# A change to a kernel

A Trainium2 kernel in raw Bass. Each change is traced through the code before it is run; then its result is given, and at the end why.

## The inputs

From the reference program:

~~~python
D_MODEL = 1024
BATCH = 1
SEQ = 256
DEPTH = 2
CHUNK = 64
Q_BLOCK = 128
N_A_LAYERS = (DEPTH + 1) // 2
N_B_LAYERS = DEPTH - N_A_LAYERS
A_HEADS = 16
A_HEAD_DIM = D_MODEL // A_HEADS
B_HEADS = 16
NOPE_DIM = 64
ROPE_DIM = 32
V_DIM = 64
Q_RANK = 768
KV_RANK = 256
ROPE_THETA = 10000.0
N_EXPERTS = 16
N_GROUPS = 4
EXPERTS_PER_GROUP = N_EXPERTS // N_GROUPS
GROUP_SCORE_TOP = 2
TOP_K = 2
D_EXPERT = 512
EPS = 1e-6
DEPTH_2 = 4
N_MIXERS = 3
N_RET = (DEPTH_2 + 2) // 3
N_MOBA = (DEPTH_2 + 1) // 3
N_DIFF = DEPTH_2 // 3
RET_HEADS = 4
RET_DK = D_MODEL // RET_HEADS
RET_DV = 2 * RET_DK
RET_CHUNK = 128
ROPE_BASE = 10000.0
ATTN_HEADS = 16
HEAD_DIM = D_MODEL // ATTN_HEADS
MOBA_BLOCK = 256
MOBA_TOPK = 3
MOBA_Q_CHUNK = 16
DIFF_HEADS = ATTN_HEADS // 2
DIFF_V_DIM = 2 * HEAD_DIM
ATTN_Q_BLOCK = 128
REL_BUCKETS = 32
REL_MAX_EXACT = REL_BUCKETS // 2
REL_MAX_DISTANCE = 1024
D_FF = 4 * D_MODEL
NEG = -1e30
_drawn_inputs = setup_inputs
def setup_inputs(seed=0):
    out = dict(first_inputs(seed))
    for name, value in second_inputs(seed + 1).items():
        if name != "x":
            out[name + "_2"] = value
    return out
def setup_inputs(seed=0):
    import zlib
    import numpy as np
    out = dict(_drawn_inputs(seed))
    spreads = {}
    factors = {'b_norm_g': 8.0,
     'b_q_norm_g': 8.0,
     'moba_q_norm_2': 8.0,
     'moba_k_norm_2': 8.0,
     'diff_q_norm_2': 8.0,
     'diff_k_norm_2': 8.0,
     'diff_subln_2': 22.395}
    for name, (base, spread) in spreads.items():
        noise = np.random.default_rng([zlib.crc32(name.encode()), seed]).standard_normal(out[name].shape)
        drawn = base * np.exp(spread * noise) if base else spread * noise
        out[name] = __import__('jax').numpy.asarray(drawn.astype(out[name].dtype))
    for name, factor in factors.items():
        out[name] = (out[name] * factor).astype(out[name].dtype)
    return out
~~~

## The kernel

This version passes the check below. Parts that the changes do not touch are left out, as marked.

~~~python
from contextlib import ExitStack
import numpy as np
import concourse.bass as bass
from concourse import mybir
F32 = mybir.dt.float32
F32R = mybir.dt.float32r
I32 = mybir.dt.int32
ALU = mybir.AluOpType
ACT = mybir.ActivationFunctionType
X = mybir.AxisListType.X
P = 128
S = 256
TB = S // P
D = 1024
KD = D // P
HEADS = 16
HD = D // HEADS
NOPE, ROPE = 64, 32
# ... lines 19 to 21 left out
EXPERTS, GROUPS = 16, 4
# ... lines 23 to 26 left out
RH, RDK, RDV = 4, 256, 512
# ... lines 28 to 30 left out
RAW = 3
HIGH = 3
# ... lines 33 to 35 left out
PIECE = 2048
# ... lines 37 to 57 left out
    ident = np.eye(P, dtype=f)
# ... lines 59 to 61 left out
    decay = np.where(rel[:, None, :] >= 0,
                     np.exp(np.maximum(rel, 0).astype(f)[:, None, :] * lg[None, :, None]), f(0)).astype(f)
    decay = decay * f(RDK ** -0.5)
    inv = (f(10000.0) ** (-np.arange(0, RDK, 2, dtype=f) / f(RDK))).astype(f)
    ang = (inv[:, None] * np.arange(S, dtype=f)[None, :]).astype(f)
    half = ROPE // 2
# ... lines 68 to 87 left out
    def __init__(self, u, chunk=None, fill=None):
        self.u, self.chunk, self.fill = u, chunk, fill
class Plan:
# ... lines 91 to 93 left out
        self.streamed = []
        self.sizes = []
    def take(self, what, k=1):
        at = self.n.get(what, 0)
# ... lines 98 to 105 left out
    def proj(self, *what, size=PIECE):
# ... lines 107 to 109 left out
    def stat(self, cols, length):
        self.stats.append((cols, 1.0 / length))
# ... lines 112 to 125 stand in the diff
    n.uses = p.fills(2)
    n.high = p.take("high", 2)
    n.feed = 2 * p.n.get("chunk", 0) + (0 if held else HIGH)
    return n
def attention_plan(p, wo, packed=True, held=False):
# ... lines 131 to 138 left out
    a.oT = p.fills(2)
    a.high = p.take("high", 2)
    a.wo = [p.chunk("rows", wo, j) for j in range(2)]
    a.update = p.take("update")
    return a
# ... lines 144 to 150 stand in the diff
    m.unit_use = [Use(p.take("use")) for _ in range(UNITS)]
    m.first = p.take("gated", UNITS)
    m.acts = nth * UNITS
    m.halves, m.evals = {}, {}
    m.gate, m.up, m.down, m.units, m.starts, m.ends, m.needs, m.takes = [], [], [], [], [], [], [], []
# ... lines 156 to 159 left out
    for at, e in enumerate(order):
# ... lines 161 to 184 left out
    m.update = p.take("update")
    return m
def mlp_plan(p, layer):
    m = Phase()
    m.rel = None
    m.norm = norm_plan(p, p.n["update"], late=True)
    m.first, m.ready = p.take("gated", FF_PARTS), p.take("ready", FF_PARTS)
# ... lines 192 to 198 left out
    m.down.append(p.chunk("rows", ("w_down_2", layer), FF_PARTS - 1))
    m.update = p.take("update")
# ... lines 201 to 207 stand in the diff
    r.stat = [p.stat(TB, RDV) for _ in range(RH)]
    r.oT = p.fills(4)
    r.high = p.take("high", 4)
    r.wo = [p.chunk("rows", ("ret_w_out_2", j), c) for c in range(RH * RDV // 512)]
    r.update = p.take("update")
# ... lines 213 to 215 left out
    a.norm = norm_plan(p, p.n["update"], late=True)
    a.proj = [p.proj("tok", name + "_w_in_2", 0, c) for c in range(6)]
# ... lines 218 to 230 left out
    p.a_norm = norm_plan(p, 0)
    p.f_logit = p.fills(1)[0]
# ... lines 233 to 241 left out
    for i, at in enumerate(range(LIGHT * PER_GROUP, EXPERTS)):
        p.moe0.halves[at] = halves[5 * i:5 * i + 5]
    for at, k in zip((13, 14, 15), (3, 2, 2)):
# ... lines 245 to 258 left out
    p.uq = [p.proj("uq", j, size=3 * 512) for j in range(3)]
# ... lines 260 to 280 left out
def build(nc, w, table, out, rel_scratch):
    plan = make_plan()
    ctx = ExitStack()
    with ctx:
        def sb(name, shape, dt=F32):
            return ctx.enter_context(nc.sbuf_tensor(name, shape, dt))
        def sem(name):
            return ctx.enter_context(nc.semaphore(name))
        raw = sb("raw", [P, RAW, PIECE])
        w_high = sb("w_high", [P, HIGH, PIECE], F32R)
        w_low = sb("w_low", [P, HIGH, PIECE], F32R)
        x = sb("x", [P, TB, D])
        hT_high = sb("hT_high", [P, KD, S], F32R)
# ... lines 294 to 301 stand in the diff
        rotary = sb("rotary", [P, 2, S])
        small = sb("small", [P, ROPE // 2 + 3 * GROUPS + LIGHT + 2])
        cols = sb("cols", [P, 2 * P])
        mod = sb("mod", [P, 112])
# ... lines 306 to 310 left out
        gain = sb("gain", [P, KD])
        gain_b = sb("gain_b", [P, KD])
# ... lines 313 to 318 stand in the diff
        recip = sb("recip", [P, 2, 4])
        lam = sb("lam", [P, 8])
# ... lines 321 to 324 left out
        route = sb("route", [P, 10, TB * EXPERTS])
        group_order = sb("group_order", [P, GROUPS], I32)
        with nc.sbuf_tensor("rounded", [P, 19 * 1024], F32R) as rounded:
            pass
        work = sb("work", [P, 19 * 1024])
# ... lines 330 to 334 left out
        ident, upto_m = squares[:, 0:P], squares[:, P:2 * P]
# ... lines 336 to 340 left out
        xn = work[:, 0:2048].rearrange("p (b n) -> p b n", b=TB)
# ... lines 342 to 367 left out
        for name, at, k in (("out_a", 11264, 2), ("moe0", 16896, 4), ("out_b", 12288, 2), ("moe1", 12288, 2)):
# ... lines 369 to 371 left out
        SLOTS = LIGHT * WIN
        xn_low = rounded[:, 0:2048].rearrange("p (b n) -> p b n", b=TB)
        win_high = rounded[:, 4096:7168].rearrange("p (k t) -> p k t", k=KD)
        win_low = rounded[:, 7168:10240].rearrange("p (k t) -> p k t", k=KD)
        xn_high = rounded[:, 10240:12288].rearrange("p (b n) -> p b n", b=TB)
# ... lines 377 to 391 left out
        r_g = work[:, 8192:12288].rearrange("p (b n) -> p b n", b=TB)
        r_o = work[:, 12288:16384].rearrange("p (b n) -> p b n", b=TB)
# ... lines 394 to 396 left out
        decay = decay_area.rearrange("p (h t) -> p h t", h=RH)
        rows = work[:, 0:256]
        lam_in = work[:, 4096:4096 + 256]
# ... lines 400 to 405 stand in the diff
        MOD = {0: 0, "kv": 48, 1: 64}
        SH1, SC1, G1, SH2, SC2, G2 = (k * KD for k in range(6))
        pairs = [ctx.enter_context(nc.psum_tensor(f"pair{i}", [P, 1024], F32)) for i in range(2)]
        Y = ctx.enter_context(nc.psum_tensor("Y", [P, 2048], F32))
# ... lines 410 to 414 left out
        c_loaded = sem("c_loaded")
# ... lines 416 to 422 stand in the diff
        fill_done = sem("fill_done")
# ... lines 424 to 429 left out
        mod_step = sem("mod_step")
# ... lines 431 to 436 stand in the diff
        emptied = [sem(f"emptied{i}") for i in range(2)]
# ... lines 438 to 443 left out
        rs_ready = sem("rs_ready")
        scaled = sem("scaled")
        kept_ready = sem("kept_ready")
# ... lines 447 to 457 left out
        xn_high_made = sem("xn_high_made")
# ... lines 459 to 479 left out
        r_taken = sem("r_taken")
# ... lines 481 to 484 left out
        vchain = sem("vchain")
        achain = sem("achain")
# ... lines 487 to 494 stand in the diff
            if use.chunk is not None:
                wait_piece(eng, 2 * use.chunk + 1)
            else:
                eng.wait_ge(fill_done, use.fill + 1)
        def wait_emptied(eng, use):
            eng.wait_ge(emptied[use.u % 2], use.u // 2 + 1)
        def wait_free(eng, use):
# ... lines 502 to 505 left out
        def r_blocks(j):
            if j < 2:
                return hT_high[:, 4 * j:4 * j + 4, :], hT_low[:, 4 * j:4 * j + 4, :]
            return gated_high[:, j - 2], gated_low[:, j - 2]
# ... lines 510 to 523 left out
        def window(k, w):
            if w < LIGHT:
                return win_high[:, k, w * WIN:(w + 1) * WIN], win_low[:, k, w * WIN:(w + 1) * WIN]
            ws = slice((w - LIGHT) * WIN, (w - LIGHT + 1) * WIN)
            return hT_high[:, k, ws], hT_low[:, k, ws]
# ... lines 529 to 545 left out
        def tokpair(ap):
            return ap.rearrange("p (b n) -> p b n", b=TB)
        def row_blocks(name, r0, c0, at=None):
# ... lines 549 to 587 left out
        def _(sp):
# ... lines 589 to 608 left out
            def load(c, src, halves=(0, 1)):
                k = src.shape[1]
                for h in halves:
                    s = 2 * c + h
                    part = src[:, h * (k // 2):(h + 1) * (k // 2)]
                    if s >= RAW:
# ... lines 615 to 621 stand in the diff
            groups = [0] * GROUPS
            def load_experts(m):
                sp.wait_ge(updated, TB * m.norm.after)
                sp.dma_start(slots, table["slots"]).then_inc(slots_loaded, 16)
                sp.wait_ge(order_ready, m.nth + 1)
# ... lines 627 to 649 left out
        def _(pool):
# ... lines 651 to 707 left out
            for r in range(plan.final_stat + 1, len(plan.stats)):
                inverse_rms(r)
                if r == plan.mlp2.norm.stat:
                    pool.dma_start(decay_area, table["decay"]).then_inc(decay_loaded, 16)
        @block.tensor
        def _(pe):
            def high_piece(s, k, n):
# ... lines 715 to 722 stand in the diff
                ps = quads(pair(use)[:, :])
                wait_free(pe, use)
                half = KD // 2
                for j in range(2):
                    if j and other_half is not None:
# ... lines 728 to 741 stand in the diff
                            kk = j * half + k
                            last = nc.tensor.matmul(ps[:, f, :], low[:, k, f * P:(f + 1) * P], hT_high[:, kk, :],
                                                    start=False, stop=(kk == KD - 1 and f % 2 == 1))
                    last.then_inc(piece_done, 1)
            def token_product(use, k_blocks=KD, n=512, other_half=None):
                ps = tokpair(pair(use)[:, :])
                wait_free(pe, use)
                half = k_blocks // 2
                for j in range(2):
                    if j and other_half is not None:
# ... lines 752 to 764 stand in the diff
                            kk = j * half + k
# ... lines 766 to 782 stand in the diff
# ... lines 783 to 827 left out
            def transposes(use, src, k0, n=4, waits=None):
                ps = quads(pair(use)[:, :])
                wait_free(pe, use)
                for b in range(TB):
                    if waits is not None:
                        waits(b)
                    for k in range(n):
# ... lines 835 to 840 stand in the diff
                        pe.wait_ge(updated, TB * (n.after - 1) + b + 1)
                    else:
# ... lines 843 to 848 stand in the diff
                return n.uses[1]
# ... lines 850 to 888 left out
                def turn_round(n):
                    qb, at = n % 2, a.unit + n
                    pe.wait_ge(probs_ready, at + 1)
                    if at >= 1:
                        pe.wait_ge(pT_ready, at)
                    for i in range(4):
                        for kb in range(qb + 1):
                            last = nc.tensor.transpose(pT_ps[:, i, kb * P:(kb + 1) * P],
                                                       probs[:, n % 3, i, kb * P:(kb + 1) * P], ident)
                    last.then_inc(pT_done, 1)
# ... lines 899 to 943 left out
            def gather_tokens(m):
# ... lines 945 to 968 left out
                for w in range(LIGHT + 2):
                    for b in range(TB):
                        last = nc.tensor.matmul(pair(use)[:, 512 + 4 * w:512 + 4 * w + 4],
                                                sel[:, b, w * WIN:(w + 1) * WIN].bitcast(F32), share[:, b, :],
# ... lines 973 to 991 stand in the diff
                            last = nc.tensor.matmul(out(m, v), window(4 * h + k, w)[0], low[:, k, :],
# ... lines 993 to 1111 left out
            def retention(r):
# ... lines 1113 to 1131 left out
                def weigh(h):
                    wait_emptied(pe, r.scores[h])
                    if r.head + h >= 2:
                        pe.wait_ge(r_taken, r.head + h - 1)
                    o = tokpair(Y[:, (h % 2) * 1024:(h % 2 + 1) * 1024])
                    sT, vs = r_s[:, h % 2], slice(h * RDV, (h + 1) * RDV)
                    nc.tensor.matmul(o[:, 0, :], sT[:, 0:P], r_v[:, 0, vs], start=True, stop=True)
# ... lines 1139 to 1152 stand in the diff
            pe.wait_ge(rows_loaded, 16 * early)
            use = plan.columns
            nc.tensor.transpose(pair(use)[:, 0:P], rows[:, 0:P], ident)
            nc.tensor.transpose(pair(use)[:, P:2 * P], rows[:, P:2 * P], ident).then_inc(fill_done, 1)
            first_modulation(0)
            first_modulation(1)
# ... lines 1159 to 1167 stand in the diff
                if j == 0:
# ... lines 1169 to 1192 left out
            experts(plan.moe0)
# ... lines 1194 to 1199 stand in the diff
            for b in range(TB):
# ... lines 1201 to 1205 left out
            for use in plan.kv_up:
# ... lines 1207 to 1212 stand in the diff
            wait_emptied(pe, plan.cqT[1])
            for use in plan.uq:
# ... lines 1215 to 1244 left out
        def _(se):
            links, fed = [0], [0]
            def link(ins):
                links[0] += 1
# ... lines 1249 to 1268 stand in the diff
                    if n.after:
                        se.wait_ge(updated, TB * (n.after - 1) + b + 1)
                    else:
                        se.wait_ge(x_loaded, 16)
                squares_of([x[:, b, :] for b in range(TB)], [scratch[:, b, :] for b in range(TB)], n.stat, waits)
# ... lines 1274 to 1285 left out
            def norm(n, g, shift=None, tmp=xn_tmp):
                if n.late:
                    norm_high(n, g, shift)
                    norm_squares(n, tokpair(qT_area))
                else:
                    if not n.again:
                        norm_squares(n, xn)
                    norm_high(n, g, shift, tmp)
                feed(n.feed)
# ... lines 1295 to 1301 left out
            def high_of(dst, use, n, g=None):
                wait_full(se, use)
                ps = quads(pair(use)[:, :])
                if g is None:
                    last = nc.scalar.activation(dst, ps, ACT.Copy)
                else:
                    for k in range(n):
                        last = nc.scalar.activation(dst[:, k, :], ps[:, k, :], ACT.Identity, scale=g[:, k:k + 1])
                last.then_inc(hT_high_made, 1)
            def attention(a, dh, qT, q_scale=None, o_scale=None):
# ... lines 1312 to 1335 left out
                for j, use in enumerate(a.oT):
                    dst = hT_high[:, 4 * j:4 * j + 4, :]
                    wait_full(se, use)
                    src = quads(pair(use)[:, :])
                    if o_scale is None:
                        nc.scalar.activation(dst, src, ACT.Copy).then_inc(hT_high_made, 1)
                    else:
# ... lines 1343 to 1354 stand in the diff
                for j, use in enumerate(m.gather):
                    wait_full(se, use)
                    if j >= 2:
                        se.wait_ge(win_ready, 6 * m.nth + j - 1)
# ... lines 1359 to 1443 left out
            def retention(r, layer):
                norm(r.norm, cols[:, N1_G + layer * KD:N1_G + (layer + 1) * KD])
                feed(2 * r.proj[3].chunk + 5)
                for c in range(4):
                    use = r.proj[4 + c]
                    copy_chunk(r_v[:, :, c * 512:(c + 1) * 512], use, tokpair(pair(use)[:, :]))
                for c in range(4):
# ... lines 1451 to 1466 stand in the diff
            se.dma_start(c_act[:], w["c"].rearrange("o (k p) -> p (o k)", p=P), allow_slow_non_contiguous=True).then_inc(c_loaded, 16)
            for dst, src in small_loads:
                se.dma_start(dst, src, allow_slow_non_contiguous=True).then_inc(rows_loaded, 16)
            se.wait_ge(c_loaded, 16)
            nc.scalar.activation(c_act[:], c_act[:], ACT.Silu).then_inc(c_ready, 1)
            norm_squares(plan.a_norm, hT_high[:].rearrange("p (b k) t -> p b (k t)", b=TB))
            se.wait_ge(const_loaded, 16 * N_CONST)
# ... lines 1474 to 1479 stand in the diff
            link(nc.scalar.activation(logw[:], logw[:], ACT.Exp, scale=-1.0))
            nc.scalar.activation(logw[:], logw[:], ACT.Ln, bias=1.0).then_inc(softplus_ready, 1)
            def by_token(proj, between=None, kept=None):
                for j, use in enumerate(proj):
                    half, area = (j % 2) * 512, (q_area, k_area, v_area)[j // 2]
# ... lines 1485 to 1571 left out
        def _(ve):
            links, fed, sums = [0], [0], [0]
            V = nc.vector
            def link(ins):
                links[0] += 1
                ins.then_inc(vchain, 1)
                ve.wait_ge(vchain, links[0])
            def empties(use, ins):
# ... lines 1580 to 1586 stand in the diff
                while fed[0] < min(n, len(plan.sizes)):
                    low(fed[0])
                    fed[0] += 1
# ... lines 1590 to 1615 left out
            def gain_of(g, scale, out=gain):
                link(V.scalar_tensor_tensor(out[:], mod[:, scale:scale + KD], 1.0, cols[:, g:g + KD],
                                            ALU.add, ALU.mult))
            def low_of(dst_low, dst_high, use, index, n, g=None):
                ve.wait_ge(hT_high_made, index + 1)
                ps = quads(pair(use)[:, :])
                if g is None:
                    last = V.tensor_tensor(dst_low, ps, dst_high.bitcast(F32), ALU.subtract)
                else:
                    for k in range(n):
                        gk = g if g.shape[1] == 1 else g[:, k:k + 1]
                        last = V.scalar_tensor_tensor(dst_low[:, k, :], ps[:, k, :], gk,
                                                      dst_high[:, k, :].bitcast(F32), ALU.mult, ALU.subtract)
                empties(use, last)
            def scale_rows(n):
                ve.wait_ge(rs_ready, n.stat + 1)
                for b in range(TB):
                    V.tensor_scalar(xn[:, b, :], x[:, b, :], rs[:, n.stat % 2, b:b + 1], None,
                                    ALU.mult).then_inc(scaled, 1)
            def norm(n, g, shift=None, tmp=None):
                if n.after and not n.late and not n.again:
                    scale_rows(n)
                tmp = xn_tmp if tmp is None else tmp
                for j, use in enumerate(n.uses):
                    ks = slice(4 * j, 4 * j + 4)
                    if shift is None:
                        low_of(hT_low[:, ks, :], hT_high[:, ks, :], use, n.high + j, 4, g[:, ks])
                        continue
                    ve.wait_ge(hT_high_made, n.high + j + 1)
                    t = quads_of(tmp, j)
                    link(V.tensor_copy(hT_high[:, ks, :], t))
                    empties(use, V.tensor_tensor(hT_low[:, ks, :], t, hT_high[:, ks, :].bitcast(F32), ALU.subtract))
                feed(n.feed)
# ... lines 1649 to 1722 left out
            def routing(m):
                R = [route[:, k, :] for k in range(10)]
# ... lines 1725 to 1747 left out
                link(V.tensor_tensor(by_block(mark), by_block(mark), spread(descending, 1, TB), ALU.mult))
# ... lines 1749 to 1754 stand in the diff
                link(V.tensor_reduce(m1, fours(R[6]), X, ALU.max))
# ... lines 1756 to 1796 left out
            def gated_low_of(at):
                ve.wait_ge(gated_high_made, at + 1)
                V.tensor_tensor(gated_low[:, at % 2], prod[:], gated_high[:, at % 2].bitcast(F32),
# ... lines 1800 to 1809 stand in the diff
                    ve.wait_ge(tmp_made, 6 * m.nth + j + 1)
                    ks = slice(2 * j, 2 * j + 2)
                    empties(use, V.tensor_copy(win_high[:, ks, :], win_tmp[:, j % 2]))
                    wait_emptied(ve, use)
                    V.tensor_tensor(win_low[:, ks, :], win_tmp[:, j % 2], win_high[:, ks, :].bitcast(F32),
                                    ALU.subtract).then_inc(win_ready, 1)
# ... lines 1816 to 1947 left out
            def rotate(dst, use, c):
# ... lines 1949 to 1957 left out
                empties(use, V.tensor_tensor(d[:, :, 1, :], r_tmp[:, 0], r_tmp[:, 1], ALU.add))
# ... lines 1959 to 1994 stand in the diff
# ... lines 1995 to 2012 left out
            V.scalar_tensor_tensor(gain[:], mod[:, SC1:SC1 + KD], 1.0, cols[:, A_G:A_G + KD],
                                   ALU.add, ALU.mult).then_inc(first_gain, 1)
            norm(plan.a_norm, gain, SH1, v_area)
# ... lines 2016 to 2022 stand in the diff
# ... lines 2023 to 2192 left out
~~~

## The check

Each version is built for the chip and then run in the instruction-level simulator with its race detector on. The run must end, and the outputs must be finite and agree with the reference within bounds. A version can fail by a data race, a semaphore race, a deadlock, NaN or inf, wrong values, a read of memory that it has not written, or a refusal by the build. The simulator fills memory that was never written with NaN and refuses most reads of bytes that still belong to an earlier tile.

## Change 1, to the kernel above

~~~diff
--- before.py
+++ after.py
@@ -112,14 +112,14 @@
         return self.take("stat")
 class Phase:
     pass
-def norm_plan(p, after, late=False, again=False, held=False):
+def norm_plan(p, after, late=False, again=False, held=False, both=False):
     n = Phase()
     n.after, n.late, n.again = after, late, again
     if not again:
         n.stat = p.stat(TB, D)
     if again:
         n.scaled = p.n["scaled"] - 1
-    elif late:
+    elif late and not both:
         n.kept = p.take("kept")
     else:
         n.scaled = p.take("scaled")
@@ -144,7 +144,7 @@
 def experts_plan(p, layer, nth, order):
     m = Phase()
     m.nth, m.order = nth, order
-    m.norm = norm_plan(p, p.n["update"], held=True)
+    m.norm = norm_plan(p, p.n["update"], late=True, held=True, both=True)
     m.router, m.ranks = p.fills(2)
     m.gather = p.fills(KD // 2)
     m.places = p.fills(1)[0]
@@ -201,7 +201,7 @@
     return m
 def retention_plan(p, j):
     r = Phase()
-    r.norm = norm_plan(p, p.n["update"])
+    r.norm = norm_plan(p, p.n["update"], late=True)
     r.proj = [p.proj("cols" if c < 4 else "tok", "ret_w_in_2", j, c) for c in range(RET_IN // 512)]
     r.scores = p.fills(RH)
     r.head = p.take("head", RH)
@@ -294,8 +294,8 @@
         hT_low = sb("hT_low", [P, KD, S], F32R)
         gated_high = sb("gated_high", [P, 2, 4, S], F32R)
         gated_low = sb("gated_low", [P, 2, 4, S], F32R)
-        thin_high = sb("thin_high", [P, 2, KD, 16], F32R)
-        thin_low = sb("thin_low", [P, 2, KD, 16], F32R)
+        thin_parts = sb("thin_parts", [P, 2, KD, 2, 16], F32R)
+        shift_row = sb("shift_row", [P, EXPERTS])
         gates = sb("gates", [P, 2, D])
         squares = sb("squares", [P, 2 * P])
         masks = sb("masks", [P, 2 * S])
@@ -313,6 +313,8 @@
         ss = sb("ss", [P, 2, 32])
         rs = sb("rs", [P, 2, 32])
         rs_kept = sb("rs_kept", [P, TB])
+        rs_squared = sb("rs_squared", [P, TB])
+        head_rs = sb("head_rs", [P, 2, TB])
         minus_half = sb("minus_half", [P, 32])
         negmax = sb("negmax", [P, 3, 4])
         expsum = sb("expsum", [P, 3, 4])
@@ -400,6 +402,8 @@
         onehot = work[0:32, 4352:4352 + 256]
         rel_in = work[0:32, 4608:4608 + 16]
         rel_rows = work[0:16, 4624:4624 + 384]
+        thin_high, thin_low = thin_parts[:, :, :, 0, :], thin_parts[:, :, :, 1, :]
+        thin_sums = work[0:2 * EXPERTS, 2048:2048 + S]
         thin = route[:, 0:8, :].rearrange("p (i k) (j n) -> p i (k j) n", i=2, j=2)
         A_G, KV_G, B_G, FFN_G, N1_G, N2_G, C_IN, BQ_G, LAT_G = 0, 8, 16, 24, 40, 72, 104, 112, 118
         MOD_B = P
@@ -416,7 +420,7 @@
         const_loaded = sem("const_loaded")
         later_loaded = sem("later_loaded")
         x_loaded = sem("x_loaded")
-        raw_loaded = [sem(f"raw_loaded{i}") for i in range(RAW)]
+        raw_loaded = [[sem(f"raw_loaded{i}_{q}") for q in range(2)] for i in range(RAW)]
         high_ready = sem("high_ready")
         low_ready = sem("low_ready")
         piece_done = sem("piece_done")
@@ -431,6 +435,11 @@
         thin_high_made = sem("thin_high_made")
         thin_ready = sem("thin_ready")
         first_gain = sem("first_gain")
+        ffn_gain = sem("ffn_gain")
+        thin_summed = sem("thin_summed")
+        thin_copied = sem("thin_copied")
+        shift_done = sem("shift_done")
+        logits_ready = sem("logits_ready")
         gate_filled = sem("gate_filled")
         gate_taken = sem("gate_taken")
         y_added = sem("y_added")
@@ -487,8 +496,10 @@
         stored = sem("stored")
         def pair(use):
             return pairs[use.u % 2]
-        def wait_raw(eng, s):
-            eng.wait_ge(raw_loaded[s % RAW], 16 * (s // RAW + 1))
+        def cut_of(what, size):
+            return 2 * size // 3 if what[0] == "uq" else size // 2
+        def wait_raw(eng, s, q):
+            eng.wait_ge(raw_loaded[s % RAW][q], 16 * (s // RAW + 1))
         def wait_piece(eng, s):
             eng.wait_ge(piece_done, s + 1)
         def wait_full(eng, use):
@@ -615,7 +626,14 @@
                         sp.wait_ge(low_ready, s - RAW + 1)
                     kk, nn = part.shape[1], part.shape[2]
                     dst = raw[:, s % RAW, 0:kk * nn].rearrange("p (k n) -> p k n", k=kk)
-                    sp.dma_start(dst, part).then_inc(raw_loaded[s % RAW], 16)
+                    if kk > 1:
+                        k1 = (kk + 1) // 2
+                        quarters = [(dst[:, 0:k1], part[:, 0:k1]), (dst[:, k1:kk], part[:, k1:kk])]
+                    else:
+                        quarters = [(dst[:, :, 0:nn // 2], part[:, :, 0:nn // 2]),
+                                    (dst[:, :, nn // 2:nn], part[:, :, nn // 2:nn])]
+                    for q, (to, src_part) in enumerate(quarters):
+                        sp.dma_start(to, src_part).then_inc(raw_loaded[s % RAW][q], 16)
             def load_range(a, b):
                 for c in range(a, b):
                     load(c, source(plan.streamed[c]))
@@ -715,8 +733,8 @@
                 return w_high[:, s % HIGH, 0:k * n].rearrange("p (k n) -> p k n", k=k)
             def low_piece(s, k, n):
                 return w_low[:, s % HIGH, 0:k * n].rearrange("p (k n) -> p k n", k=k)
-            def wait_high(s):
-                pe.wait_ge(high_ready, s + 1)
+            def wait_high(s, q=1):
+                pe.wait_ge(high_ready, 2 * s + q + 1)
             def wait_low(s):
                 pe.wait_ge(low_ready, s + 1)
             def transposed_product(use, other_half=None):
@@ -728,14 +746,14 @@
                         wait_emptied(pe, other_half)
                     s = 2 * use.chunk + j
                     high, low = high_piece(s, half, 512), low_piece(s, half, 512)
-                    wait_high(s)
-                    for f in range(4):
-                        for k in range(half):
-                            kk = j * half + k
-                            nc.tensor.matmul(ps[:, f, :], high[:, k, f * P:(f + 1) * P], hT_high[:, kk, :],
-                                             start=(kk == 0 and f % 2 == 0), stop=False)
-                            nc.tensor.matmul(ps[:, f, :], high[:, k, f * P:(f + 1) * P], hT_low[:, kk, :],
-                                             start=False, stop=False)
+                    for f, k in [(f, k) for q in range(2) for f in range(4) for k in range(2 * q, 2 * q + 2)]:
+                        if f == 0 and k % 2 == 0:
+                            wait_high(s, k // 2)
+                        kk = j * half + k
+                        nc.tensor.matmul(ps[:, f, :], high[:, k, f * P:(f + 1) * P], hT_high[:, kk, :],
+                                         start=(kk == 0 and f % 2 == 0), stop=False)
+                        nc.tensor.matmul(ps[:, f, :], high[:, k, f * P:(f + 1) * P], hT_low[:, kk, :],
+                                         start=False, stop=False)
                     wait_low(s)
                     for f in range(4):
                         for k in range(half):
@@ -752,13 +770,16 @@
                         wait_emptied(pe, other_half)
                     s = 2 * use.chunk + j
                     high, low = high_piece(s, half, n), low_piece(s, half, n)
-                    wait_high(s)
-                    for b in range(TB):
+                    first = (half + 1) // 2 if half > 1 else half
+                    for b, k in [(b, k) for ks in (range(first), range(first, half)) for b in range(TB) for k in ks]:
                         bs = slice(b * P, (b + 1) * P)
-                        for k in range(half):
-                            kk = j * half + k
-                            nc.tensor.matmul(ps[:, b, 0:n], hT_high[:, kk, bs], high[:, k, :], start=(kk == 0), stop=False)
-                            nc.tensor.matmul(ps[:, b, 0:n], hT_low[:, kk, bs], high[:, k, :], start=False, stop=False)
+                        if b == 0 and k == 0:
+                            wait_high(s, 0 if half > 1 else 1)
+                        elif b == 0 and k == first:
+                            wait_high(s)
+                        kk = j * half + k
+                        nc.tensor.matmul(ps[:, b, 0:n], hT_high[:, kk, bs], high[:, k, :], start=(kk == 0), stop=False)
+                        nc.tensor.matmul(ps[:, b, 0:n], hT_low[:, kk, bs], high[:, k, :], start=False, stop=False)
                     wait_low(s)
                     for b in range(TB):
                         for k in range(half):
@@ -766,17 +787,30 @@
                             last = nc.tensor.matmul(ps[:, b, 0:n], hT_high[:, kk, b * P:(b + 1) * P], low[:, k, :],
                                                     start=False, stop=(kk == k_blocks - 1))
                     last.then_inc(piece_done, 1)
-            def thin_product(use, which):
+            def thin_product(use, which, nth, other_half):
                 wait_free(pe, use)
+                for k in range(KD):
+                    if k == KD // 2:
+                        wait_emptied(pe, other_half)
+                    both = thin_parts[:, which, k].rearrange("p i n -> p (i n)")
+                    nc.tensor.matmul(pair(use)[0:32, 0:S], both, hT_high[:, k, :], start=(k == 0), stop=False)
+                    last = nc.tensor.matmul(pair(use)[0:16, 0:S], thin_high[:, which, k, :], hT_low[:, k, :],
+                                            start=False, stop=(k == KD - 1))
+                last.then_inc(thin_summed, 1)
+                pe.wait_ge(thin_copied, nth + 1)
                 for b in range(TB):
-                    bs = slice(b * P, (b + 1) * P)
-                    ps = pair(use)[:, b * 16:(b + 1) * 16]
-                    for k in range(KD):
-                        nc.tensor.matmul(ps, hT_high[:, k, bs], thin_high[:, which, k, :], start=(k == 0), stop=False)
-                        nc.tensor.matmul(ps, hT_low[:, k, bs], thin_high[:, which, k, :], start=False, stop=False)
-                        last = nc.tensor.matmul(ps, hT_high[:, k, bs], thin_low[:, which, k, :],
-                                                start=False, stop=(k == KD - 1))
+                    ps, tokens = pair(use)[:, 512 + b * 16:512 + (b + 1) * 16], thin_sums[:, b * P:(b + 1) * P]
+                    nc.tensor.matmul(ps, tokens, ident[0:32, 0:16], start=True, stop=False)
+                    last = nc.tensor.matmul(ps, tokens, ident[0:32, 16:32], start=False, stop=True)
                 last.then_inc(fill_done, 1)
+            def shift_product(m):
+                for k in range(KD):
+                    at = MOD[m.nth] + SH2 + k
+                    shift = mod[:, at:at + 1].to_broadcast([P, P])
+                    nc.tensor.matmul(Y[:, 1536:1536 + EXPERTS], shift, thin_high[:, 1, k, :].bitcast(F32), start=(k == 0), stop=False)
+                    last = nc.tensor.matmul(Y[:, 1536:1536 + EXPERTS], shift, thin_low[:, 1, k, :].bitcast(F32),
+                                            start=False, stop=(k == KD - 1))
+                last.then_inc(shift_done, 1)
             def mod_product(m, out):
                 wait_mod(pe, m, 8)
                 for f in range(4):
@@ -835,6 +869,9 @@
                         last = nc.tensor.transpose(ps[:, k, b * P:(b + 1) * P],
                                                    src[:, b, (k0 + k) * P:(k0 + k + 1) * P], ident)
                 last.then_inc(fill_done, 1)
+            def keep_busy(n):
+                for _ in range(n):
+                    nc.tensor.matmul(Y[:, 0:P], ident, upto_m, start=True, stop=True)
             def norm(n, between=None):
                 def waits(b):
                     if n.late:
@@ -843,6 +880,8 @@
                         pe.wait_ge(scaled, TB * n.scaled + b + 1)
                 transposes(n.uses[0], x if n.late else xn, 0, waits=waits)
                 transposes(n.uses[1], x if n.late else xn, 4)
+                if n.after and not n.late:
+                    keep_busy(8)
                 if between is not None:
                     between()
                 wait_emptied(pe, n.uses[0])
@@ -973,19 +1012,22 @@
                                                 start=(b == 0), stop=(b == TB - 1))
                 last.then_inc(fill_done, 1)
             def experts(m):
-                wait_emptied(pe, norm(m.norm))
-                thin_product(m.router, 1)
+                other_half = norm(m.norm, lambda: shift_product(m))
+                thin_product(m.router, 1, m.nth + 1, other_half)
+                keep_busy(8)
                 place_tokens(m)
+                keep_busy(8)
                 gather_tokens(m)
                 def into_hidden(c, out, units, h):
                     s = 2 * c + h
                     high, low = high_piece(s, 4, 512), low_piece(s, 4, 512)
-                    wait_high(s)
-                    for v, w in units:
-                        for k in range(4):
-                            x_high, x_low = window(4 * h + k, w)
-                            nc.tensor.matmul(out(m, v), x_high, high[:, k, :], start=(h == 0 and k == 0), stop=False)
-                            nc.tensor.matmul(out(m, v), x_low, high[:, k, :], start=False, stop=False)
+                    for q in range(2):
+                        wait_high(s, q)
+                        for v, w in units:
+                            for k in range(2 * q, 2 * q + 2):
+                                x_high, x_low = window(4 * h + k, w)
+                                nc.tensor.matmul(out(m, v), x_high, high[:, k, :], start=(h == 0 and k == 0), stop=False)
+                                nc.tensor.matmul(out(m, v), x_low, high[:, k, :], start=False, stop=False)
                     wait_low(s)
                     for v, w in units:
                         for k in range(4):
@@ -1139,14 +1181,18 @@
                     nc.tensor.matmul(o[:, 1, :], sT[:, P:S], r_v[:, 0, vs], start=True, stop=False)
                     nc.tensor.matmul(o[:, 1, :], sT[:, S:S + P], r_v[:, 1, vs],
                                      start=False, stop=True).then_inc(r_pv_done, 1)
+                def turn_round(h):
+                    pe.wait_ge(r_taken, r.head + h + 1)
+                    transposes(r.oT[h], r_o, 4 * h)
                 scores(0)
                 for h in range(RH):
                     if h + 1 < RH:
                         scores(h + 1)
+                    if h >= 2:
+                        turn_round(h - 2)
                     weigh(h)
-                pe.wait_ge(r_taken, r.head + RH)
-                for j in range(4):
-                    transposes(r.oT[j], r_o, 4 * j)
+                turn_round(2)
+                turn_round(3)
                 for j in range(4):
                     wait_emptied(pe, r.oT[j])
                     down_product(r.wo[j], *r_blocks(j), j == 0, j == 3)
@@ -1159,9 +1205,9 @@
             def the_other_two():
                 first_modulation(2)
                 first_modulation(3)
-            wait_emptied(pe, norm(plan.a_norm, the_other_two))
+            other_half = norm(plan.a_norm, the_other_two)
             pe.wait_ge(thin_ready, 1)
-            thin_product(plan.f_logit, 0)
+            thin_product(plan.f_logit, 0, 0, other_half)
             for j in range(6):
                 token_product(plan.a_proj[j])
                 use, ones_m = plan.cum[j], ones_col.to_broadcast([P, P])
@@ -1194,6 +1240,7 @@
             for mod_use in plan.kv_mods:
                 modulation(mod_use)
             token_product(plan.kv_down, KD, KV_RANK + ROPE, norm(plan.kv_norm))
+            keep_busy(20)
             pe.wait_ge(latent_ready, 1)
             use = plan.ckvT
             wait_free(pe, use)
@@ -1207,6 +1254,7 @@
                 token_product(use, 2)
             token_product(plan.dq[0], other_half=norm(plan.b_norm))
             token_product(plan.dq[1], KD, 256)
+            keep_busy(20)
             pe.wait_ge(latent_ready, 2)
             transposes(plan.cqT[0], cq, 0)
             transposes(plan.cqT[1], cq, 4, 2)
@@ -1249,20 +1297,23 @@
                 ins.then_inc(achain, 1)
                 se.wait_ge(achain, links[0])
             def high(s):
-                n = plan.sizes[s]
-                wait_raw(se, s)
+                ends = (0, cut_of(plan.streamed[s // 2], plan.sizes[s]), plan.sizes[s])
                 if s >= HIGH:
                     wait_piece(se, s - HIGH)
-                nc.scalar.activation(w_high[:, s % HIGH, 0:n], raw[:, s % RAW, 0:n], ACT.Copy).then_inc(high_ready, 1)
+                for q in range(2):
+                    wait_raw(se, s, q)
+                    part = slice(ends[q], ends[q + 1])
+                    nc.scalar.activation(w_high[:, s % HIGH, part], raw[:, s % RAW, part], ACT.Copy).then_inc(high_ready, 1)
             def feed(n):
                 while fed[0] < min(n, len(plan.sizes)):
                     high(fed[0])
                     fed[0] += 1
-            def squares_of(src, dst, stat, waits=None):
+            def squares_of(src, dst, stat, waits=None, scales=None):
                 for b in range(TB):
                     if waits is not None:
                         waits(b)
-                    last = nc.scalar.activation(dst[b], src[b], ACT.Square, accum_out=ss[:, stat % 2, b:b + 1])
+                    scale = {} if scales is None else {"scale": scales[:, b:b + 1]}
+                    last = nc.scalar.activation(dst[b], src[b], ACT.Square, accum_out=ss[:, stat % 2, b:b + 1], **scale)
                 last.then_inc(squared, 1)
             def norm_squares(n, scratch):
                 def waits(b):
@@ -1343,12 +1394,17 @@
                         nc.scalar.activation(dst, src, ACT.Identity, scale=o_scale).then_inc(hT_high_made, 1)
                 feed(min(2 * a.wo[0] + 5, 2 * a.wo[1] + a.ahead))
                 feed(2 * a.wo[1] + a.ahead)
+            def copy_thin(use, nth):
+                se.wait_ge(thin_summed, nth + 1)
+                nc.scalar.activation(thin_sums, pair(use)[0:32, 0:S], ACT.Copy).then_inc(thin_copied, 1)
             def experts(m, layer):
-                norm(m.norm, gain, MOD[layer] + SH2)
+                se.wait_ge(ffn_gain, m.nth + 1)
+                norm(m.norm, gain)
+                copy_thin(m.router, m.nth + 1)
+                se.wait_ge(logits_ready, m.nth + 1)
+                nc.scalar.activation(route[:, 0, :], route[:, 0, :], ACT.Sigmoid).then_inc(emptied[m.router.u % 2], 1)
+                se.wait_ge(scaled, TB * (m.norm.scaled + 1))
                 nc.scalar.activation(xn_high, xn, ACT.Copy).then_inc(xn_high_made, 1)
-                wait_full(se, m.router)
-                nc.scalar.activation(route[:, 0, :], pair(m.router)[:, 0:TB * EXPERTS],
-                                     ACT.Sigmoid).then_inc(emptied[m.router.u % 2], 1)
                 def modulated_copy(dst, src, k):
                     at = MOD[layer] + SH2 + k
                     return nc.scalar.activation(dst, src, ACT.Identity, bias=mod[:, at:at + 1], scale=gain[:, k:k + 1])
@@ -1451,16 +1507,20 @@
                     use = r.proj[8 + c]
                     feed(2 * use.chunk + 4)
                     wait_full(se, use)
-                    nc.scalar.activation(r_g[:, :, c * 512:(c + 1) * 512], tokpair(pair(use)[:, :]),
-                                         ACT.Silu).then_inc(emptied[use.u % 2], 1)
+                    se.wait_ge(kept_ready, r.norm.kept + 1)
+                    for b in range(TB):
+                        last = nc.scalar.activation(r_g[:, b, c * 512:(c + 1) * 512], tokpair(pair(use)[:, :])[:, b, :],
+                                                    ACT.Silu, scale=rs_kept[:, b:b + 1])
+                    last.then_inc(emptied[use.u % 2], 1)
                     feed(2 * use.chunk + 5)
                 for h in range(RH):
                     se.wait_ge(r_pv_done, r.head + h + 1)
                     o = tokpair(Y[:, (h % 2) * 1024:(h % 2 + 1) * 1024])
                     squares_of([o[:, b, :] for b in range(TB)],
-                               [r_o[:, b, h * RDV:(h + 1) * RDV] for b in range(TB)], r.stat[h])
-                for j, use in enumerate(r.oT):
-                    high_of(r_blocks(j)[0], use, 4)
+                               [r_o[:, b, h * RDV:(h + 1) * RDV] for b in range(TB)], r.stat[h], scales=rs_kept)
+                    if h:
+                        high_of(r_blocks(h - 1)[0], r.oT[h - 1], 4)
+                high_of(r_blocks(3)[0], r.oT[3], 4)
                 for c in r.wo[:-1]:
                     feed(2 * c + 5)
                 feed(2 * r.wo[-1] + 4)
@@ -1474,6 +1534,7 @@
             nc.scalar.activation(thin_high[:, 0], thin[:, 0], ACT.Copy).then_inc(thin_high_made, 1)
             se.wait_ge(first_gain, 1)
             norm_high(plan.a_norm, gain, MOD[0] + SH1, v_area)
+            copy_thin(plan.f_logit, 0)
             feed(HIGH)
             wait_emptied(se, plan.f_logit)
             link(nc.scalar.activation(logw[:], cumq[:], ACT.Abs))
@@ -1580,7 +1641,7 @@
                 ins.then_inc(emptied[use.u % 2], 1)
             def low(s):
                 n, part = plan.sizes[s], raw[:, s % RAW, 0:plan.sizes[s]]
-                ve.wait_ge(high_ready, s + 1)
+                ve.wait_ge(high_ready, 2 * s + 2)
                 V.tensor_tensor(w_low[:, s % HIGH, 0:n], part, w_high[:, s % HIGH, 0:n].bitcast(F32),
                                 ALU.subtract).then_inc(low_ready, 1)
             def feed(n):
@@ -1749,6 +1810,8 @@
                 link(V.tensor_reduce(first, by_block(mark), X, ALU.max))
                 V.tensor_tensor(by_block(here), by_block(mark), spread(first, 2, GROUPS), ALU.is_equal).then_inc(here_ready, 1)
                 ve.wait_ge(here_ready, m.nth + 1)
+                ve.wait_ge(xn_high_made, m.nth + 1)
+                V.tensor_tensor(xn_low, xn, xn_high.bitcast(F32), ALU.subtract)
                 m1, m2 = R[5][:, 0:8], R[5][:, 8:16]
                 link(V.tensor_tensor(fours(R[6]), fours(sel_), spread(top1, 2, 4), ALU.is_ge))
                 link(V.tensor_tensor(fours(R[6]), fours(R[6]), spread(descending, 1, G8), ALU.mult))
@@ -1800,10 +1863,20 @@
                                 ALU.subtract).then_inc(gated_ready, 1)
             def experts(m, layer):
                 wait_emptied(ve, (plan.out_a_mods, plan.out_b_mods)[layer][-1][1])
-                gain_of(FFN_G + layer * KD, MOD[layer] + SC2)
-                norm(m.norm, gain, MOD[layer] + SH2)
-                ve.wait_ge(xn_high_made, m.nth + 1)
-                V.tensor_tensor(xn_low, xn, xn_high.bitcast(F32), ALU.subtract)
+                V.scalar_tensor_tensor(gain[:], mod[:, MOD[layer] + SC2:MOD[layer] + SC2 + KD], 1.0,
+                                       cols[:, FFN_G + layer * KD:FFN_G + (layer + 1) * KD],
+                                       ALU.add, ALU.mult).then_inc(ffn_gain, 1)
+                ve.wait_ge(ffn_gain, m.nth + 1)
+                norm(m.norm, gain)
+                scale_rows(m.norm)
+                ve.wait_ge(shift_done, m.nth + 1)
+                link(V.tensor_copy(shift_row[:], Y[:, 1536:1536 + EXPERTS]))
+                wait_full(ve, m.router)
+                for b in range(TB):
+                    last = V.scalar_tensor_tensor(route[:, 0, b * EXPERTS:(b + 1) * EXPERTS],
+                                                  pair(m.router)[:, 512 + b * EXPERTS:512 + (b + 1) * EXPERTS],
+                                                  rs[:, m.norm.stat % 2, b:b + 1], shift_row[:], ALU.mult, ALU.add)
+                last.then_inc(logits_ready, 1)
                 wait_emptied(ve, m.router)
                 routing(m)
                 for j, use in enumerate(m.gather):
@@ -1959,36 +2032,49 @@
                 wait_emptied(ve, use)
             def retention(r, layer):
                 norm(r.norm, cols[:, N1_G + layer * KD:N1_G + (layer + 1) * KD])
+                ve.wait_ge(rs_ready, r.norm.stat + 1)
+                of_tokens = rs[:, r.norm.stat % 2, 0:TB]
+                V.tensor_tensor(rs_squared[:], of_tokens, of_tokens, ALU.mult)
+                V.tensor_copy(rs_kept[:], of_tokens).then_inc(kept_ready, 1)
                 for c in range(4):
                     feed(2 * r.proj[c].chunk + 4)
                     rotate((r_qT, r_kT)[c // 2], r.proj[c], c % 2)
                     feed(2 * r.proj[c].chunk + 5)
-                feed(2 * r.proj[11].chunk + 5)
+                feed(2 * r.proj[11].chunk + 4)
                 def start(h):
                     use = r.scores[h]
                     wait_full(ve, use)
                     sT = r_s[:, h % 2]
-                    V.tensor_tensor(sT[:, 0:S], decay[:, h, :], pair(use)[:, 0:S], ALU.mult)
-                    empties(use, V.tensor_tensor(sT[:, S:S + P], decay[:, h, 0:P], pair(use)[:, 512:512 + P], ALU.mult))
+                    V.scalar_tensor_tensor(sT[:, 0:S], pair(use)[:, 0:S], rs_squared[:, 0:1], decay[:, h, :],
+                                           ALU.mult, ALU.mult)
+                    empties(use, V.scalar_tensor_tensor(sT[:, S:S + P], pair(use)[:, 512:512 + P], rs_squared[:, 1:2],
+                                                        decay[:, h, 0:P], ALU.mult, ALU.mult))
                 def finish(h):
                     ve.wait_ge(rs_ready, r.stat[h] + 1)
+                    link(V.tensor_tensor(head_rs[:, h % 2, :], rs[:, r.stat[h] % 2, 0:TB], rs_kept[:], ALU.mult))
                     if h == 0:
                         wait_emptied(ve, r.proj[11])
                     o = tokpair(Y[:, (h % 2) * 1024:(h % 2 + 1) * 1024])
                     vs = slice(h * RDV, (h + 1) * RDV)
                     for b in range(TB):
-                        last = V.scalar_tensor_tensor(r_o[:, b, vs], o[:, b, :], rs[:, r.stat[h] % 2, b:b + 1],
+                        last = V.scalar_tensor_tensor(r_o[:, b, vs], o[:, b, :], head_rs[:, h % 2, b:b + 1],
                                                       r_g[:, b, vs], ALU.mult, ALU.mult)
                     last.then_inc(r_taken, 1)
+                def lows(j):
+                    high_part, low_part = r_blocks(j)
+                    low_of(low_part, high_part, r.oT[j], r.high + j, 4)
                 ve.wait_ge(decay_loaded, 16 if r is plan.ret0 else 32)
                 start(0)
                 for h in range(RH):
                     if h + 1 < RH:
                         start(h + 1)
+                    if h == 0:
+                        feed(2 * r.proj[11].chunk + 5)
+                    if h >= 2:
+                        lows(h - 2)
                     finish(h)
-                for j, use in enumerate(r.oT):
-                    high_part, low_part = r_blocks(j)
-                    low_of(low_part, high_part, use, r.high + j, 4)
+                lows(2)
+                lows(3)
                 for c in r.wo[:-1]:
                     feed(2 * c + 5)
                 update(r.wo[3])
@@ -2016,7 +2102,7 @@
             wait_full(ve, plan.f_logit)
             empties(plan.f_logit, V.tensor_tensor(
                 cumq[:], spread(b_f[:, :], 1, TB),
-                pair(plan.f_logit)[:, 0:TB * HEADS].rearrange("p (b h) -> p b h", b=TB), ALU.add))
+                pair(plan.f_logit)[:, 512:512 + TB * HEADS].rearrange("p (b h) -> p b h", b=TB), ALU.add))
             ve.wait_ge(softplus_ready, 1)
             V.scalar_tensor_tensor(logf[:], cumq[:], 0.0, logw[:], ALU.min, ALU.subtract).then_inc(logf_ready, 1)
             def turns():
~~~

### Trace

1. The hunks, in order.
- `norm_plan` gains `both`. Experts becomes late and takes `scaled`. Retention becomes late and takes `kept`.
- `thin_high` and `thin_low` become views of `thin_parts`. `shift_row`, `rs_squared`, `head_rs` and `thin_sums` (work[0:32, 2048:2304]) are new.
- `raw_loaded` becomes 3x2. Five semaphores are new. `cut_of` and split loads are added.
- `high_ready` counts two per piece. The products run by part.
- `thin_product` is reversed, and `shift_product` (Y bank 3) and `keep_busy` (Y bank 0) are new.
- Retention's turns are interleaved, and token scales move after the products.
- Experts forms logits on the Vector engine. `xn_low` moves into `routing`.

2. Split loads. A [4,512] half gives k1=2, so the first DMA covers columns 0:1024. `cut_of` gives 2048//2=1024. For uq, kk=3 gives k1=2, 1024 columns, and 2*1536//3=1024. A [2,1024] half cuts at 1024. With kk=1 the cut is nn//2. The [4,288] half cuts at 576 if its recorded size is 1152; that argument is left out. Each slot and part has its own semaphore, so two DMAs in flight never share a count, which is the danger the Trainium skill's DMA page describes. Slot reuse waits `low_ready`, and low(s) waits `2 * s + 2`, which follows both Scalar reads.

3. Piece counts. high(s) increments twice in order. `wait_high(s, q)` waits 2s+1 or 2s+2, and the default q=1 keeps unchanged callers on the whole piece. s=0 gives 1 and 2; s=5 gives 11 and 12. w_high reuse still waits piece s-3.

4. Do the reordered matmuls break accumulation? In `transposed_product`, f=0,k=0 starts bank 0. f=1,k=0 has start False and finds clear bits, so it overwrites; f=2 starts bank 1. The second q contains no kk=0, so no bits are cleared midway. In `token_product`, b=0 and b=1 are in separate banks, each started at kk=0. With half=1 the second range is empty and `wait_high(s, 1)` covers the piece. `into_hidden` outputs are 512 wide, one bank each, so starting several before finishing any is safe. The PSUM page's rule on two open groups concerns one shared bank.

5. `thin_product`. The first matmul writes rows 0:32 at columns 0:256: rows 0:16 take the high weight, rows 16:32 the low weight. The second adds high weight times hT_low to rows 0:16. Only kk=0 starts. The Scalar copy waits `thin_summed`; PE waits `thin_copied` at 1, 2, 3 for f_logit, moe0, moe1. The back product has K=32: ident[0:32,0:16] selects rows 0:16 and ident[0:32,16:32] selects rows 16:32, which adds the low part. Outputs are at 512+16b, in the other bank. b=1's start clears bits only after b=0 is complete. Both readers moved to 512. k=4 waits the second norm half; the first was waited inside `norm`.

6. Could the copy deadlock? On Scalar, `norm_high`, the squares and a held feed of nothing new precede `copy_thin`. The Vector releases both norm halves before `scale_rows` waits `rs_ready`. For a_norm the Vector's feed waits for pieces Scalar converts after `copy_thin`, yet both halves were emptied earlier. No cycle.

7. `shift_product`. It sums shift times weight over partitions and k, giving shift·W in every row. It follows both transposes, which waited `updated` for both tokens and, through `wait_free`, both earlier fills. Old Y reads are therefore done. The write of mod itself is in left-out lines; the Vector's own wait on the last mod fill suggests that this release covers it. The Vector copies after `shift_done` with a link. The logits are rs·(xgW)+shift·W, one PSUM input, and the last write increments `logits_ready` before the Sigmoid.

8. `keep_busy` writes Y[:,0:128]. In experts the Vector may be reading bank 3, a different bank. In kv_norm, `scaled` follows squares that follow `updated`, so Y is free. At the two keep_busy(20) sites the printed consumers use pairs. `place_tokens` is left out.

9. Does raw hT reach the expert products, given that `window` uses hT for w >= LIGHT? `sel` covers LIGHT+2 windows, and `6 * m.nth` counts six fillings against four gathers, so two more fillings exist for those windows. That fits hT being rewritten from selected tokens with `modulated_copy`. Those lines are left out; no printed line feeds raw hT to them.

10. xn order. `scale_rows` writes xn, and Scalar waits TB*(scaled+1) before xn_high. The Vector waits `xn_high_made`, then overwrites xn with xn_low elementwise. This sits after `here_ready` but before the later routing results needed to build `sel`. A gather that waits for `sel` is therefore covered, though its wait is unprinted. Scalar reaches xn_high without needing anything after that point.

11. Retention algebra. Raw q and k each lack one token scale, and v lacks the key's. Key block 0 takes rs_squared[:,0:1] and block 1 takes [:,1:2]. The query scale enters the squares through `rs_kept` and the output through `head_rs`. The gate uses Silu with scale `rs_kept`, after `kept_ready`. `head_rs` is linked before its scalar read. `rs_squared` is unlinked, but `tensor_copy`, rotations and feeds with waits lie before its first read.

12. Retention turns. PE order: S0 S1 W0 S2 W1 S3 T0 W2 T1 W3 T2 T3; the fill order is still scores, then oT. T0 needs finish(0) and scores[2] emptied by start(2). Vector h=2 is start(3), lows(0), finish(2); Scalar after squares(1) does high(0), then squares(2). T1 needs finish(1) and start(3), both earlier. Vector h=3 does lows(1), which Scalar supplies after squares(2). T2 needs finish(2), T3 finish(3). Every wait points backward. hT is overwritten only after proj[11], and scores(3) precedes T0.

13. Statistic slots. norm uses slot n%2, and head 1 reuses it after the Vector has copied it. Head 2 reuses head 0's slot after W2 waited r_taken for finish(0). The delayed feed +5 follows start(1); Scalar's matching piece needs only proj[11].

14. Late squares now write `qT_area` in experts and retention. Could this hit `slots` or `decay_area`? Their bounds are left out. The Vector waits `rs_ready` before writing r_qT, so that overlap would be ordered. A preloaded decay overlap cannot be excluded or shown.

15. No printed line gives a fault. The riskiest new access is the interleaved hT overwrite with its Y reads, closed by `pe.wait_ge(r_taken, r.head + h + 1)` and in-order fills. The residual risk is the unseen extent of `qT_area`. The forecast is that the version passes.

Verdict before the run: it passes the check (chance of passing: 77 in 100).

### Result

The version passed the check. It also gave the right result on a Trainium2 chip.

## Why change 1 passed

A near version failed with a data race:

~~~text
PsumBankConflict: PSUM bank conflict (core 0): PE WRITE(Y) and the earlier DVE READ(Y) both use PSUM bank 4, partitions 0-31, and nothing orders them: the earlier instruction is DVE instruction #191 and engine PE is only synchronized with DVE instructions through #188.
Prior Instruction I-20849 : DVE TensorCopy wait:S[shift_done]>=1 out=[dt.float32@shift_row_set:[[16, 128], [1, 16]]] in=[dt.float32@Y_set:[[2048, 128], [1, 16]]]  update:S[vchain]++1
[cut]
~~~

From that version to this one:

~~~diff
--- before.py
+++ after.py
@@ -808,6 +808,6 @@
                     at = MOD[m.nth] + SH2 + k
                     shift = mod[:, at:at + 1].to_broadcast([P, P])
-                    nc.tensor.matmul(Y[:, 0:EXPERTS], shift, thin_high[:, 1, k, :].bitcast(F32), start=(k == 0), stop=False)
-                    last = nc.tensor.matmul(Y[:, 0:EXPERTS], shift, thin_low[:, 1, k, :].bitcast(F32),
+                    nc.tensor.matmul(Y[:, 1536:1536 + EXPERTS], shift, thin_high[:, 1, k, :].bitcast(F32), start=(k == 0), stop=False)
+                    last = nc.tensor.matmul(Y[:, 1536:1536 + EXPERTS], shift, thin_low[:, 1, k, :].bitcast(F32),
                                             start=False, stop=(k == KD - 1))
                 last.then_inc(shift_done, 1)
@@ -1871,5 +1871,5 @@
                 scale_rows(m.norm)
                 ve.wait_ge(shift_done, m.nth + 1)
-                link(V.tensor_copy(shift_row[:], Y[:, 0:EXPERTS]))
+                link(V.tensor_copy(shift_row[:], Y[:, 1536:1536 + EXPERTS]))
                 wait_full(ve, m.router)
                 for b in range(TB):
~~~

The weakest place is the `keep_busy(8)` that follows `thin_product` in `experts`. It writes `Y[:, 0:P]`, the first Y bank, without a wait of its own.

The last Vector event PE has by then is the release of `other_half` inside `thin_product`; `thin_copied` comes from Scalar. The Vector copy into `shift_row` runs later: after `norm` come the two multiplies of `scale_rows`, then the copy. Nothing before that `keep_busy` waits for it.

The passing version puts the sum at `Y[:, 1536:1536 + EXPERTS]`. Columns are fp32 and a bank holds 512, so this is the fourth Y bank, which `keep_busy` never touches.

The near version used `Y[:, 0:EXPERTS]`. Its message names bank 4, the first after the four banks of the pairs, and a DVE TensorCopy into `shift_row`, #191, with PE synchronized only through #188. The gap of three fits two multiplies and the copy. The PE write is not named; it is likely one of this `keep_busy`.

The deciding rule is in the message, and the Trainium skill's PSUM page agrees: two engines on one bank and quadrant must be ordered, and different banks do not collide.

The trace in hindsight. The forecast was right. Step 8 decided it: `keep_busy` writes `Y[:,0:128]` while "the Vector may be reading bank 3, a different bank". It did not spell out that no wait orders the two, and step 15 named the retention interleaving as riskiest instead.

Steps 4 (the placement behind `out(m, v)`), 7 (when `mod` is written), 8 (`place_tokens`), 9 (raw hT), 10 (`sel`) and 14 (`qT_area`) rested on left-out lines. The simulator result settles those doubts for the checked runs, and the chip run gave the right values.

To carry over. When filler matmuls are added to a PSUM bank, list every other engine's access to that bank and the quadrants they write; for each earlier access find the wait by which PE is synchronized with it, and for each later one the wait by which that engine is synchronized with the filler; without one, add such a wait or put the value in another bank.
